# A change to a kernel

A Trainium2 kernel in Tile. Each change is traced through the code before it is run; then its result is given, and at the end why.

## The inputs

From the reference program:

~~~python
D_MODEL = 1024
BATCH = 1
SEQ = 512
DEPTH = 1
DEC_BATCH = 8
DEC_SEQ = 4
PAST_LEN = 2048
PAGE_SIZE = 128
D_MIX = D_MODEL
D_ATTN = D_MIX // 2
D_GMLP = D_MIX - D_ATTN
HEAD_DIM = 64
N_HEADS = D_ATTN // HEAD_DIM
N_KV = 2
GQA = N_HEADS // N_KV
WINDOW = 128
ROPE_THETA = 10000.0
CHUNK = 128
G_DIM = 64
G_HEADS = D_GMLP // G_DIM
D_FF = 2816
EPS = 1e-6
Q_W = N_HEADS * HEAD_DIM
KV_W = N_KV * HEAD_DIM
D_IN = Q_W + 2 * KV_W + 2 * D_GMLP
kernel_name = "hymba_swa_sink_gmlp_macaron_step"
_first_inputs = setup_inputs
_narrow_inputs = setup_inputs
~~~

The reference program's inputs, by name, type and shape:

~~~text
x_prompt: float32 [1, 512, 1024]
x_sample: float32 [8, 4, 1024]
cache_k_win: float32 [1, 8, 128, 2, 64]
cache_v_win: float32 [1, 8, 128, 2, 64]
norm_ffn1: float32 [1, 1024]
ffn1_gate: float32 [1, 1024, 2816]
ffn1_up: float32 [1, 1024, 2816]
ffn1_down: float32 [1, 2816, 1024]
norm_mix: float32 [1, 1024]
w_in: float32 [1, 1024, 1792]
attn_sinks: float32 [1, 8]
gmlp_v_norm: float32 [1, 512]
gmlp_w_s: float32 [1, 8, 128, 128]
gmlp_b_s: float32 [1, 8, 128]
norm_attn_out: float32 [1, 512]
norm_gmlp_out: float32 [1, 512]
w_out: float32 [1, 1024, 1024]
norm_ffn2: float32 [1, 1024]
ffn2_gate: float32 [1, 1024, 2816]
ffn2_up: float32 [1, 1024, 2816]
ffn2_down: float32 [1, 2816, 1024]
norm_final: float32 [1024]
~~~

## The kernel

This version passes the check below. Parts that the changes do not touch are left out, as marked.

~~~python
import numpy as np
import concourse.bass as bass
import concourse.tile as tile
from concourse import mybir
F32 = mybir.dt.float32
F32R = mybir.dt.float32r
AF = mybir.ActivationFunctionType
ALU = mybir.AluOpType
PSUM = bass.MemoryType.PSUM
D = 1024
ND = 8
DFF = 2816
NF = 22
NP = 512
NSMP = 32
# ... lines 16 to 24 stand in the diff
        self.tc = tc
        self.nc = tc.nc
        self.a = a
        self.side = []
        self.credit = 0.0
        self.n3 = 0
# ... lines 31 to 36 left out
    def _advance(self):
        g = self.side[0][0]
        try:
            self.side[0][1] = next(g)
        except StopIteration:
            self.side.pop(0)
    def drain(self):
        while self.side:
            self._advance()
        self.credit = 0.0
    def add_side(self, gen, first=0.0):
        if not self.side:
            self.credit = 0.0
        self.side.append([gen, first])
    def defer(self, holder, fn):
        self.deferred.append(fn)
        self.flush(holder, 2)
    def flush(self, holder, keep=0):
        while self.deferred and ("R" in holder or len(self.deferred) > keep):
            if "R" not in holder:
                self.drain()
            self.deferred.pop(0)()
    def stream(self, units):
        self.units = units
        self.pieces = []
        for ui, (ap, nk) in enumerate(units):
            for c in range(2):
                self.pieces.append((ui, c, nk))
        self.raw = {}
        self.w = {}
# ... lines 67 to 90 stand in the diff
    def conv_lo(self, parts=1):
        i = self.next_lo
        if i >= len(self.pieces):
            return
        self.next_lo += 1
        w = self.pieces[i][2] * 128 // parts
        l = self.p_w.tile([128, 1024], F32R, tag="wl", name=f"wl{i}")
        for j in range(parts):
            s = slice(j * w, (j + 1) * w)
            self.nc.vector.tensor_tensor(l[:, s], self.raw[i][:, s], self.w[i][0][:, s], op=ALU.subtract)
        self.w[i][1] = l
        del self.raw[i]
        self.load_one()
    def conv_step(self):
        self.conv_lo()
        self.conv_hi()
    def gemm_T(self, acc, piece, off, rhs_h, rhs_l, order, gs=(0, 1)):
        mm = self.nc.tensor.matmul
        wh, wl = self.w[piece]
        n = len(order)
        for i, k in enumerate(order):
            ws = slice((off + k) * 128, (off + k) * 128 + 128)
            first, last = i == 0, i == n - 1
# ... lines 114 to 121 left out
    def acc(self, name, three=False):
        if three:
            self.n3 += 1
            if self.n3 % 3 == 0:
                return self.p_sp.tile([128, 2, 512], F32, tag="sp", name=name)
        return self.p_acc.tile([128, 2, 512], F32, tag="acc", name=name)
# ... lines 128 to 134 stand in the diff
            t0 = min(s * 128, NT - 128)
            nc.tensor.matmul(pss[:, s:s + 1], ss[:, t0:t0 + 128], self.ones[:, 0:1], start=True, stop=True)
# ... lines 137 to 143 stand in the diff
        dg = self.p_st.tile([128, 5, 128], F32, tag="sq", name=f"dg_{tag}")
# ... lines 145 to 151 stand in the diff
        nc.tensor.matmul(b1[:, 0:128], self.ones, dg[:, 4, :], start=True, stop=True)
        R = self.p_st.tile([128, NT], F32, tag="R", name=f"R_{tag}")
# ... lines 154 to 160 stand in the diff
            return
        n = x_ap.shape[-1]
# ... lines 163 to 176 stand in the diff
            v = (lambda t: self.g2(t)) if len(gs) == 2 else (lambda t: t)
            src = ad[:, :, :HT] if len(gs) == 2 else ad[:, gs[0], :HT]
            nc.vector.scalar_tensor_tensor(out=v(xm), in0=src, scalar=0.5, in1=v(xm), op0=ALU.mult, op1=ALU.add)
        groups = [(0,), (1,)] if last and final else [(0, 1)]
        for gs in groups:
            for m in range(ND):
# ... lines 183 to 186 left out
                if last:
                    if final:
                        final(m, gs[0])
                    else:
                        post(m)
                if nf > 4 or m % 2:
                    self.conv_step()
# ... lines 194 to 204 stand in the diff
                    self.conv_step()
                    s = p_f.tile([128, NT], F32, tag="s", name=f"s{tag}_{f}")
                    def ev_gate(ag=ag, s=s):
                        nc.vector.tensor_tensor(self.g2(s), ag[:, :, :HT], self.g2(holder["R"]), op=ALU.mult)
# ... lines 209 to 219 left out
                        nc.vector.tensor_tensor(s, s, holder["R"], op=ALU.mult)
# ... lines 221 to 224 left out
                self.flush(holder)
                self.down(tag, ci, f0, nf, pc, H, post, final)
                pc += ND if nf > 4 else ND // 2
        return pc
    def rh(self, k):
# ... lines 230 to 239 stand in the diff
        tc = self.tc
        a = self.a
        mm = nc.tensor.matmul
        g2 = self.g2
        from contextlib import ExitStack
        scratch = ExitStack()
# ... lines 246 to 259 stand in the diff
            gv = pm.tile([128, 5, 512], F32, name="gv")
# ... lines 261 to 267 stand in the diff
                nm, es, sm, mm_, rd = (st[:, i, :nh] for i in range(5))
                nc.vector.tensor_tensor(mm_, mx, sink, op=ALU.max)
                nc.vector.tensor_scalar(nm, mm_, -1.0, None, op0=ALU.mult)
                nc.vector.tensor_tensor(es, sink, mm_, op=ALU.subtract)
                nc.scalar.activation(es, es, AF.Exp)
                for h in range(nh):
                    nc.scalar.activation(so[:, h, :w], so[:, h, :w], AF.Exp, bias=nm[:, h:h + 1],
                                         accum_out=sm[:, h:h + 1])
                return st
            def norms(so, st, nh, w):
# ... lines 278 to 280 left out
                for h in range(nh):
                    nc.vector.tensor_scalar(so[:, h, :w], so[:, h, :w], rd[:, h:h + 1], None, op0=ALU.mult)
            def scores(n, jp):
                q0 = n * 128
# ... lines 285 to 291 stand in the diff
                for g in range(2):
# ... lines 293 to 300 stand in the diff
                        nc.vector.tensor_tensor_reduce(so[:, h, :w], sp[:, g, jj * 256:jj * 256 + w],
                                                       maskp[:, 256 - w:256], scale=0.125, scalar=-3.0e38,
                                                       op0=ALU.add, op1=ALU.max, accum_out=mx[:, h:h + 1])
            def probs(n):
                so, mx, w = S[n]
                S["st", n] = exps(so, mx, sinkb, 8, w, n)
            def pnorm(n):
                so, mx, w = S[n]
                norms(so, S["st", n], 8, w)
            def transp(n, kb, g):
                so, mx, w = S[n]
                tp = self.p_ms.tile([128, 512], F32, tag=("tr", "po")[g], name=f"tp{n}_{kb}_{g}")
# ... lines 313 to 318 left out
            def pv(n):
                nkb = S[n][2] // 128
                po = self.p_ms.tile([128, 512], F32, tag="tr", name=f"po{n}")
                for kb in range(nkb):
                    for g in range(2):
                        mm(po[g * 64:(g + 1) * 64, :], vt[:, n - nkb + 1 + kb, g * 64:(g + 1) * 64],
# ... lines 325 to 348 stand in the diff
                    nc.vector.tensor_tensor_reduce(so[:, g, :], sr[:, g, 0:160], masks, scale=0.125,
                                                   scalar=-3.0e38, op0=ALU.add, op1=ALU.max,
                                                   accum_out=mx[:, g:g + 1])
                S["s"] = (so, exps(so, mx[:, 0:2], self.cols[:, 40:42], 2, 160, "s"))
            def sample_T():
                so, st = S["s"]
                norms(so, st, 2, 160)
                tp = self.p_ms.tile([128, 512], F32, tag="tr", name="tps")
# ... lines 357 to 363 left out
            def sample_pv():
                t = S["sPT"]
                po = self.p_ms.tile([128, 512], F32, tag="po", name="pos")
                for g in range(2):
                    gs = slice(g * 64, g * 64 + 64)
# ... lines 369 to 374 left out
            def k_out():
                tp = self.p_ms.tile([128, 512], F32, tag="po", name="tpk")
                nc.tensor.transpose(tp[:, 0:128], kT[:, 384:512], self.ident)
                nc.tensor.transpose(tp[0:32, 128:256], kT[:, NP:NT], self.ident)
                ko = t544("ko")[:, 0:256].rearrange("p (g k) -> p g k", g=2)
                nc.vector.tensor_copy(ko[:, 0, :], tp[:, 0:128])
                nc.vector.tensor_copy(ko[0:32, 1, :], tp[0:32, 128:256])
                nc.gpsimd.dma_start(out=a["kwp"], in_=ko[:, 0, :])
# ... lines 383 to 388 stand in the diff
                        nc.tensor.transpose(tp[:, s * 128:(s + 1) * 128], vT[:, s * 128:(s + 1) * 128], self.ident)
                    nc.vector.tensor_copy(vt, tp.rearrange("p (s d) -> p s d", s=4))
                    return
                tp = self.p_ms.tile([128, 512], F32, tag="po", name="tpvs")
                nc.tensor.transpose(tp[0:32, 0:128], vT[:, NP:NT], self.ident)
                nc.vector.tensor_copy(vs, tp[0:32, 0:128])
# ... lines 395 to 481 stand in the diff
                yield 500.0
                v_out(1)
                yield 800.0
                sample_scores2()
                yield 800.0
# ... lines 487 to 496 left out
                pnorm(0)
                yield 2000.0
                for n in range(4):
                    for kb in range(S[n][2] // 128):
# ... lines 501 to 514 stand in the diff
                        yield 300.0
                        scores(n + 2, 0)
# ... lines 517 to 549 stand in the diff
                if i == 0:
# ... lines 551 to 577 stand in the diff
            def tok_gemm(out, s, p):
                t0, tn = s * 128, (128 if s < 4 else 32)
                for k in range(ND):
                    wh, wl = self.w[p + k // 4]
                    ws = slice((k % 4) * 256, (k % 4) * 256 + 256)
                    oo = out[:tn, 0, 0:256]
                    xh, xl = self.xh[:, k, t0:t0 + tn], self.xl[:, k, t0:t0 + tn]
                    mm(oo, xh, wh[:, ws], start=(k == 0), stop=False)
# ... lines 586 to 600 stand in the diff
            for j in range(4):
                ac = self.acc(f"zu{j}")
                self.gemm_T(ac, pc, 0, self.rh, self.rl, range(ND))
                pc += 1
                nc.vector.tensor_tensor(g2(u[:, j, :]), ac[:, :, :HT], g2(R), op=ALU.mult)
                S["u", j] = 1
# ... lines 607 to 612 stand in the diff
            self.xo = [0, 1, 2, 3, 8, 9, 10, 11]
            for half in range(2):
# ... lines 615 to 623 stand in the diff
                    if m % 2:
                        self.conv_step()
                    def ev_a(m=m, ac=ac):
# ... lines 627 to 642 stand in the diff
        a = self.a
# ... lines 644 to 650 stand in the diff
                    units.append((a[f"wd{l}_{ci}"][mp], nf if nf > 4 else 2 * nf))
            if l == 1:
                for i in range(7):
                    units.append((a["win"][i], 8))
# ... lines 655 to 658 left out
        with ExitStack() as ctx:
# ... lines 660 to 666 left out
            self.p_ms = pool("ms", 1, space=PSUM)
            ctx.enter_context(tc.manual_schedule())
            self.x = self.p_c.tile([128, ND, NT], F32, name="x")
            self.xh = self.p_c.tile([128, 12, NT], F32R, name="xh")
            self.xl = self.p_c.tile([128, 12, NT], F32R, name="xl")
# ... lines 672 to 684 stand in the diff
            nc.vector.memset(self.ones, 1.0)
            self.mhalf = self.p_c.tile([128, 6], F32, name="mhalf")
# ... lines 687 to 710 stand in the diff
                if k == 4:
                    self.conv_hi()
# ... lines 713 to 726 stand in the diff
                if m == ND - 1:
                    gen = self.final_norm(ss3, g)
                    if g == 0:
                        self.add_side(gen, 1500.0)
                    else:
                        self.drain()
# ... lines 733 to 735 left out
    def final_norm(self, ss, g):
# ... lines 737 to 739 left out
        pss = self.p_ms.tile([128, 512], F32, tag="tr", name=f"pssf{g}")
        for s, o in enumerate(offs):
            nc.tensor.matmul(pss[:, s:s + 1], ss[:, t0 + o:t0 + o + 128], self.ones[:, 0:1], start=True, stop=True)
        var = self.p_st.tile([128, 6], F32, tag="var", name=f"varf{g}")
# ... lines 744 to 746 left out
        dg = self.p_st.tile([128, 5, 128], F32, tag="sq", name=f"dgf{g}")
# ... lines 748 to 750 left out
        pR = self.p_ms.tile([128, 512], F32, tag="po", name=f"pRf{g}")
# ... lines 752 to 754 left out
        for m in range(ND):
            xm = self.x[:, m, t0:t0 + HT]
# ... lines 757 to 761 left out
def _tables():
# ... lines 763 to 769 left out
    mask_p = np.where((dist >= 0) & (dist < 128), 0.0, -1e30).astype(np.float32)
# ... lines 771 to 775 left out
    mask_s = np.concatenate([c1, c2], axis=1).astype(np.float32)
    return rope.astype(np.float32), mask_p, mask_s
def _arrange(i):
# ... lines 779 to 781 left out
    xt = np.concatenate([f["x_prompt"][0], f["x_sample"].reshape(NSMP, D)]).T
    d["x"] = C(xt.reshape(ND, 128, NT).transpose(1, 0, 2))
    for l in (1, 2):
        g = f[f"ffn{l}_gate"][0].reshape(ND, 128, NF, 128)
        u = f[f"ffn{l}_up"][0].reshape(ND, 128, NF, 128)
# ... lines 787 to 793 stand in the diff
            else:
                t = t.reshape(nf, 128, 2, 2, 2, 128)
                d[f"wd{l}_{ci}"] = C(t.transpose(2, 1, 3, 4, 0, 5).reshape(2, 128, 2, 2 * nf * 128))
    w = f["w_in"][0]
    q, k, v, u, gv = np.split(w, [512, 640, 768, 1280], axis=1)
# ... lines 799 to 804 left out
    wo = np.stack([wa, wo[512:]]).reshape(2, 4, 128, 2, 2, 2, 128)
    d["wout"] = C(wo.transpose(0, 3, 2, 4, 5, 1, 6).reshape(4, 128, 2, 1024))
    col = lambda n: f[n].reshape(-1, 128).T
    ga = f["norm_attn_out"].reshape(2, 4, 64).transpose(1, 0, 2).reshape(4, 128).T
# ... lines 809 to 815 stand in the diff
                           vc.transpose(1, 0, 2, 3).reshape(128, 8, 128)], axis=1))
    d["kc"] = C(kc.reshape(8, 128, 128))
    d["vcr"] = C(vc.reshape(8, 128, 128))
    d["gvg"] = C(f["gmlp_v_norm"].reshape(1, 512))
    ws = f["gmlp_w_s"][0]
    d["wst"] = C(ws.transpose(2, 0, 1))
    wss = np.zeros((8, 4, 8, 8, 4), np.float32)
# ... lines 823 to 857 left out
~~~

## The check

Each version is built for the chip and then run in the instruction-level simulator with its race detector on. The run must end, and the outputs must be finite and agree with the reference within bounds. A version can fail by a data race, a semaphore race, a deadlock, NaN or inf, wrong values, a read of memory that it has not written, or a refusal by the build. The simulator fills memory that was never written with NaN and refuses most reads of bytes that still belong to an earlier tile. Tile gives a tile its slot at its first write; tiles of one tag take their slots in the order in which the code first writes them, while other ready work may be reordered; a deadlock over slots is found when the kernel is built.

## Change 1, to the kernel above

~~~diff
--- before.py
+++ after.py
@@ -16,9 +16,9 @@
 NT = NP + NSMP
 HT = NT // 2
 EPS = 1e-6
-CHUNKS = [(0, 6), (6, 6), (12, 6), (18, 4)]
+CHUNKS = {1: [(0, 4), (4, 6), (10, 6), (16, 6)], 2: [(0, 6), (6, 6), (12, 6), (18, 4)]}
 P_MM = 113.4
-RAW_BUFS = 5
+RAW_BUFS = 4
 W_BUFS = 5
 class Prog:
     def __init__(self, tc, a):
@@ -67,24 +67,38 @@
         self.next_load = 0
         self.next_hi = 0
         self.next_lo = 0
-    def load_one(self, parts=1):
+        self.late = {}
+    def load_one(self, parts=1, between=None):
         i = self.next_load
         if i >= len(self.pieces):
             return
         self.next_load += 1
+        if i in self.late:
+            self.late[i]()
         ui, c, nk = self.pieces[i]
         t = self.p_raw.tile([128, 1024], F32, tag="raw", name=f"raw{i}")
         w = nk * 128 // parts
         for j in range(parts):
             self.nc.sync.dma_start(out=t[:, j * w:(j + 1) * w], in_=self.units[ui][0][:, c, j * w:(j + 1) * w])
+            if between:
+                between(j)
         self.raw[i] = t
-    def conv_hi(self, parts=1):
+    def conv_part(self, i, j, parts):
+        w = self.pieces[i][2] * 128 // parts
+        s = slice(j * w, (j + 1) * w)
+        h, l = self.w[i]
+        self.nc.scalar.activation(h[:, s], self.raw[i][:, s], AF.Copy)
+        self.nc.vector.tensor_tensor(l[:, s], self.raw[i][:, s], h[:, s], op=ALU.subtract)
+    def conv_hi(self, parts=1, now=True):
         i = self.next_hi
         if i >= len(self.pieces):
             return
         self.next_hi += 1
         w = self.pieces[i][2] * 128 // parts
         h = self.p_w.tile([128, 1024], F32R, tag="wh", name=f"wh{i}")
+        if not now:
+            self.w[i] = [h, self.p_w.tile([128, 1024], F32R, tag="wl", name=f"wl{i}")]
+            return
         for j in range(parts):
             self.nc.scalar.activation(h[:, j * w:(j + 1) * w], self.raw[i][:, j * w:(j + 1) * w], AF.Copy)
         self.w[i] = [h, None]
@@ -128,7 +142,7 @@
     @staticmethod
     def g2(ap):
         return ap.rearrange("p (g n) -> p g n", g=2)
-    def rstat(self, ss, n, tag, holder):
+    def rstat(self, ss, n, tag, holder, wait=2700.0):
         nc = self.nc
         pss = self.p_ms.tile([128, 8], F32, tag="tr", name=f"pss_{tag}")
         for s in range(5):
@@ -137,7 +151,7 @@
         nc.tensor.matmul(pss[0:32, 5:6], ss[:, NP:NT], self.ones[:, 0:1], start=True, stop=True)
         var = self.p_st.tile([128, 6], F32, tag="var", name=f"var_{tag}")
         rs = self.p_st.tile([128, 6], F32, tag="rs", name=f"rs_{tag}")
-        nc.gpsimd.memset(var[:, 5:6], 1.0)
+        nc.vector.memset(var[:, 5:6], 1.0)
         nc.vector.tensor_scalar(var[:, 0:5], pss[:, 0:5], 1.0 / n, EPS, op0=ALU.mult, op1=ALU.add)
         nc.vector.tensor_scalar(var[0:32, 5:6], pss[0:32, 5:6], 1.0 / n, EPS, op0=ALU.mult, op1=ALU.add)
         nc.gpsimd.tensor_tensor(rs, var, self.mhalf, op=ALU.pow)
@@ -145,7 +159,7 @@
         nc.vector.tensor_tensor(dg, self.ident[:, None, :].to_broadcast([128, 5, 128]),
                                 rs[:, 0:5][:, :, None].to_broadcast([128, 5, 128]), op=ALU.mult)
         holder["rs"] = rs
-        yield 3600.0
+        yield wait
         b0 = self.p_ms.tile([128, 512], F32, tag="tr", name=f"rb0_{tag}")
         b1 = self.p_ms.tile([128, 512], F32, tag="po", name=f"rb1_{tag}")
         nc.tensor.matmul(b0, self.ones, dg[:, 0:4, :], start=True, stop=True)
@@ -154,7 +168,7 @@
         nc.scalar.copy(R[:, 0:NP], b0)
         nc.vector.tensor_copy(R[:, NP:NT], b1[:, 96:128])
         holder["R"] = R
-    def sq_acc(self, x_ap, ss, first, tag):
+    def sq_acc(self, x_ap, ss, first, tag, eng=None):
         nc = self.nc
         if first:
             nc.scalar.activation(ss, x_ap, AF.Square)
@@ -163,14 +177,14 @@
         sq = self.p_st.tile([128, 5, 128], F32, tag="sq", name=f"sq_{tag}")
         sq = sq.rearrange("p a b -> p (a b)")[:, 0:n]
         nc.scalar.activation(sq, x_ap, AF.Square)
-        nc.vector.tensor_tensor(ss, ss, sq, op=ALU.add)
+        (eng or nc.vector).tensor_tensor(ss, ss, sq, op=ALU.add)
     def split_gain(self, x_ap, gcol, hi, lo):
         nc = self.nc
-        nc.vector.tensor_scalar(hi, x_ap, gcol, None, op0=ALU.mult)
+        nc.scalar.activation(hi, x_ap, AF.Copy, scale=gcol)
         nc.vector.scalar_tensor_tensor(out=lo, in0=x_ap, scalar=gcol, in1=hi, op0=ALU.mult, op1=ALU.subtract)
     def down(self, tag, ci, f0, nf, pc, H, post, final):
         nc = self.nc
-        last = ci == len(CHUNKS) - 1
+        last = ci == 3
         def add_half(ad, m, gs):
             lo, hi = gs[0] * HT, gs[-1] * HT + HT
             xm = self.x[:, m, lo:hi]
@@ -194,11 +208,11 @@
     def ffn(self, tag, piece0, holder, post, final=None):
         nc = self.nc
         tc = self.tc
-        st = {}
+        chunks = CHUNKS[1 if tag == "a" else 2]
         with tc.tile_pool(name=f"h_{tag}", bufs=1) as p_h, tc.tile_pool(name=f"f_{tag}", bufs=2) as p_f:
             H = {}
             pc = piece0
-            for ci, (f0, nf) in enumerate(CHUNKS):
+            for ci, (f0, nf) in enumerate(chunks):
                 for f in range(f0, f0 + nf):
                     ag = self.acc(f"ag{tag}_{f}", True)
                     self.gemm_T(ag, pc, 0, self.rh, self.rl, range(ND))
@@ -230,10 +244,20 @@
         return self.xh[:, self.xo[k], :]
     def rl(self, k):
         return self.xl[:, self.xo[k], :]
-    def post_norm(self, gains, ss, tag):
+    def post_norm(self, gains, ss, tag, lag=0):
+        def hi(m):
+            self.nc.scalar.activation(self.rh(m), self.x[:, m, :], AF.Copy, scale=gains[:, m:m + 1])
+            self.sq_acc(self.x[:, m, :], ss, m == 0, f"{tag}{m}", self.nc.gpsimd)
+        def lo(m):
+            self.nc.vector.scalar_tensor_tensor(out=self.rl(m), in0=self.x[:, m, :], scalar=gains[:, m:m + 1],
+                                                in1=self.rh(m), op0=ALU.mult, op1=ALU.subtract)
         def f(m):
-            self.split_gain(self.x[:, m, :], gains[:, m:m + 1], self.rh(m), self.rl(m))
-            self.sq_acc(self.x[:, m, :], ss, m == 0, f"{tag}{m}")
+            hi(m)
+            if m >= lag:
+                lo(m - lag)
+            if m == ND - 1:
+                for i in range(ND - lag, ND):
+                    lo(i)
         return f
     def mix(self, pc, hold):
         nc = self.nc
@@ -246,14 +270,18 @@
         with tc.tile_pool(name="mx", bufs=1) as pm, tc.tile_pool(name="mxr", bufs=2) as pr, scratch:
             pb = scratch.enter_context(tc.tile_pool(name="mxb", bufs=2))
             def big(name):
-                return pb.tile([128, 2304], F32, tag="big", name=name)
+                return pb.tile([128, 2048], F32, tag="big", name=name)
             rC, rS, maskp, masks, sinkb = self.pre
-            kcv = big("kcv")[:, 0:2048].rearrange("p (i b s) -> p i b s", i=2, b=8)
+            kcv = big("kcv").rearrange("p (i b s) -> p i b s", i=2, b=8)
             nc.gpsimd.dma_start(out=kcv, in_=a["kcv"])
             kct, vc = kcv[:, 0], kcv[:, 1]
             qT = pm.tile([128, 4, NT], F32, name="qT")
             yT = qT
-            qs = pm.tile([128, 8, 4, 4], F32, name="qs")
+            qs = pm.tile([128, 2, 8, 4, 4], F32, name="qs")
+            nc.gpsimd.memset(qs, 0.0)
+            KH = pm.tile([128, 2, NP], F32R, name="KH")
+            KL = pm.tile([128, NP], F32R, name="KL")
+            Q = (self.xh, self.xl)
             kT = pm.tile([128, NT], F32, name="kT")
             vt = pm.tile([128, 4, 128], F32, name="vt")
             vs = pm.tile([32, 128], F32, name="vs")
@@ -261,7 +289,7 @@
             u = pm.tile([128, 4, NT], F32, name="u")
             ssa = self.p_st.tile([128, NT], F32, tag="ss", bufs=1, name="ssa")
             def t544(name):
-                return pr.tile([128, NT], F32, tag="t", bufs=5, name=name)
+                return pr.tile([128, NT], F32, tag="t", bufs=4, name=name)
             S = {}
             def exps(so, mx, sink, nh, w, key):
                 st = pr.tile([128, 5, 8], F32, tag="smst", bufs=2, name=f"st{key}")
@@ -285,7 +313,7 @@
                 k0 = max(0, q0 - 128)
                 w = q0 + 128 - k0
                 if jp == 0:
-                    S[n] = (big(f"so{n}")[:, 0:2048].rearrange("p (h s) -> p h s", h=8),
+                    S[n] = (big(f"so{n}").rearrange("p (h s) -> p h s", h=8),
                             pr.tile([128, 8], F32, tag="mx", name=f"mx{n}"), w)
                 so, mx, w = S[n]
                 sp = self.p_sp.tile([128, 2, 512], F32, tag="sp", name=f"sp{n}_{jp}")
@@ -293,8 +321,9 @@
                     gs = slice(g * 64, g * 64 + 64)
                     for jj in range(2):
                         j = jp * 2 + jj
-                        mm(sp[:, g, jj * 256:jj * 256 + w], qT[gs, j, q0:q0 + 128], kT[gs, k0:k0 + w],
-                           start=True, stop=True)
+                        o = sp[:, g, jj * 256:jj * 256 + w]
+                        mm(o, Q[g][:, 8 + j, q0:q0 + 128], KH[:, g, k0:k0 + w], start=True, stop=False)
+                        mm(o, Q[g][gs, 8 + j, q0:q0 + 128], KL[gs, k0:k0 + w], start=False, stop=True)
                 for g in range(2):
                     for jj in range(2):
                         h = g * 4 + jp * 2 + jj
@@ -325,24 +354,21 @@
                            S["PT", n, kb, g], start=(kb == 0), stop=(kb == nkb - 1))
                 nc.vector.tensor_copy(yT[:, :, n * 128:(n + 1) * 128], po.rearrange("p (j q) -> p j q", j=4))
             def sample_scores1():
-                qsv = qs.rearrange("p b j t -> p (b j t)")
                 sp = self.p_sp.tile([128, 2, 512], F32, tag="sp", name="sps")
+                qsv = qs.rearrange("p g b j t -> p g b (j t)")
                 for b in range(8):
-                    for g in range(2):
-                        gs = slice(g * 64, g * 64 + 64)
-                        mm(sp[:, g, b * 16:(b + 1) * 16], kct[gs, b, :], qsv[gs, b * 16:(b + 1) * 16],
-                           start=True, stop=True)
-                sT = t544("sT")[:, 0:256].rearrange("p (g k) -> p g k", g=2)
-                nc.scalar.copy(sT, sp[:, :, 0:128])
-                S["sT"] = sT
+                    mm(sp[:, 0, b * 32:(b + 1) * 32], kct[:, b, :], qsv[:, :, b, :], start=True, stop=True)
+                sT = t544("sT")[:, 0:256].rearrange("p (g b k) -> p g b k", g=2, b=8)
+                nc.scalar.copy(sT, sp[:, 0, 0:256].rearrange("p (b g k) -> p g b k", b=8, g=2))
+                S["sT"] = sT.rearrange("p g b k -> p g (b k)")
             def sample_scores2():
-                qsv = qs.rearrange("p b j t -> p (b j t)")
+                qsv = qs.rearrange("p g b j t -> p g (b j t)")
                 sT = S["sT"]
                 sr = self.p_sp.tile([128, 2, 512], F32, tag="sp", name="srow")
                 for g in range(2):
                     gs = slice(g * 64, g * 64 + 64)
                     nc.tensor.transpose(sr[:, g, 0:128], sT[:, g, :], self.ident)
-                    mm(sr[:, g, 128:160], qsv[gs, :], kT[gs, NP:NT], start=True, stop=True)
+                    mm(sr[:, g, 128:160], qsv[gs, g, :], kT[gs, NP:NT], start=True, stop=True)
                 so = t544("sos")[:, 0:320].rearrange("p (g k) -> p g k", g=2)
                 mx = pr.tile([128, 8], F32, tag="mx", name="mxs")
                 for g in range(2):
@@ -383,6 +409,7 @@
                 for b in range(8):
                     nc.gpsimd.dma_start(out=a["kws"][b, 124:128, :], in_=ko[b * 4:(b + 1) * 4, 1, :])
             def v_out(part):
+                vT = vt_["T"]
                 if part == 0:
                     tp = self.p_ms.tile([128, 512], F32, tag="tr", name="tpv")
                     for s in range(4):
@@ -395,87 +422,82 @@
                 nc.gpsimd.dma_start(out=a["vwp"], in_=vt[:, 3, :])
                 for b in range(8):
                     nc.gpsimd.dma_start(out=a["vws"][b, 124:128, :], in_=vs[b * 4:(b + 1) * 4, :])
-            def y_sq(src, ss, tag):
-                for i in range(4):
-                    self.sq_acc(src[:, i, :], ss, i == 0, f"{tag}{i}")
             def y_split():
                 for i in range(4):
-                    self.split_gain(yT[:, i, :], self.cols[:, 32 + i:33 + i], self.xh[:, 8 + i, :],
-                                    self.xl[:, 8 + i, :])
-            def y_apply(o, src, gcol, hd):
-                R = hd["R"]
-                def lo(i):
-                    nc.vector.tensor_tensor(self.xl[:, o + i, :], src[:, i, :], self.xh[:, o + i, :],
-                                            op=ALU.subtract)
-                for i in range(4):
-                    nc.vector.scalar_tensor_tensor(out=src[:, i, :], in0=src[:, i, :], scalar=gcol[:, i:i + 1],
-                                                   in1=R, op0=ALU.mult, op1=ALU.mult)
-                    nc.scalar.activation(self.xh[:, o + i, :], src[:, i, :], AF.Copy)
-                    if i:
-                        lo(i - 1)
-                lo(3)
+                    g, hi, lo = self.cols[:, 32 + i:33 + i], self.xh[:, 8 + i, :], self.xl[:, 8 + i, :]
+                    nc.vector.tensor_scalar(hi, yT[:, i, :], g, None, op0=ALU.mult)
+                    nc.vector.scalar_tensor_tensor(out=lo, in0=yT[:, i, :], scalar=g, in1=hi, op0=ALU.mult,
+                                                   op1=ALU.subtract)
             def gv_act():
                 nc.gpsimd.memset(ssv, 1.0)
                 for s in range(5):
                     tn = 128 if s < 4 else 32
                     nc.scalar.activation(gv[:tn, s, :], gv[:tn, s, :], AF.Gelu_apprx_tanh)
+            def gv_sq():
                 for s in range(5):
                     tn = 128 if s < 4 else 32
                     sqv = t544(f"sqv{s}")
-                    nc.scalar.activation(sqv[:tn, 0:512], gv[:tn, s, :], AF.Square, accum_out=ssv[:tn, s:s + 1])
-            def gv_norm(wts):
-                nc.vector.tensor_scalar(ssv, ssv, 1.0 / 512, EPS, op0=ALU.mult, op1=ALU.add)
+                    nc.vector.tensor_tensor_reduce(sqv[:tn, 0:512], gv[:tn, s, :], gv[:tn, s, :], scale=1.0, scalar=0.0,
+                                                   op0=ALU.mult, op1=ALU.add, accum_out=ssv[:tn, s:s + 1])
+            def gv_norm():
+                nc.gpsimd.tensor_scalar(ssv, ssv, 1.0 / 512, EPS, op0=ALU.mult, op1=ALU.add)
                 nc.gpsimd.tensor_tensor(rv, ssv, self.mhalf, op=ALU.pow)
                 for s in range(5):
                     tn = 128 if s < 4 else 32
-                    nc.vector.scalar_tensor_tensor(out=gv[:tn, s, :], in0=gv[:tn, s, :], scalar=rv[:tn, s:s + 1],
-                                                   in1=wts["gvg"][:tn, :], op0=ALU.mult, op1=ALU.mult)
-                nc.gpsimd.dma_start(out=a["gvp"], in_=gv[:, 3, :])
-                nc.gpsimd.dma_start(out=a["gvs"], in_=gv[:32, 4, :])
+                    nc.vector.tensor_scalar(gv[:tn, s, :], gv[:tn, s, :], rv[:tn, s:s + 1], None, op0=ALU.mult)
+            def gv_out(wts):
+                for s, tn, n in ((3, 128, "gvp"), (4, 32, "gvs")):
+                    t = t544(n)[:, 0:512]
+                    nc.gpsimd.tensor_tensor(t[:tn, :], gv[:tn, s, :], wts["gvg"][:tn, :], op=ALU.mult)
+                    nc.gpsimd.dma_start(out=a[n], in_=t[:tn, :])
             def spatial_weights():
                 t = big("sgw")
                 w = {"gvg": t[:, 0:512], "wst": t[:, 512:1536].rearrange("p (h t) -> p h t", h=8),
                      "bst": t[:, 1536:2048].rearrange("p (i t) -> p i t", i=4),
-                     "wss": t[0:32, 2048:2304].rearrange("p (h t) -> p h t", h=8)}
-                nc.gpsimd.dma_start(out=w["gvg"], in_=a["gvg"].to_broadcast([128, 512]))
-                nc.gpsimd.dma_start(out=w["wst"], in_=a["wst"])
-                nc.gpsimd.dma_start(out=w["wss"], in_=a["wss"])
+                     "wss": rC[0:32, 0:256].rearrange("p (h t) -> p h t", h=8)}
+                nc.sync.dma_start(out=w["gvg"], in_=a["gvg"].to_broadcast([128, 512]))
+                nc.sync.dma_start(out=w["wst"], in_=a["wst"])
+                nc.sync.dma_start(out=w["wss"], in_=a["wss"])
                 for e in range(2):
-                    nc.gpsimd.dma_start(out=w["bst"][e * 64:(e + 1) * 64],
+                    nc.sync.dma_start(out=w["bst"][e * 64:(e + 1) * 64],
                                         in_=a["bs"][e:e + 1].to_broadcast([64, 4, 128]))
                 for n, q in (("wst", 128), ("wss", 32)):
                     nc.gpsimd.affine_select(out=w[n], in_=w[n], pattern=[[0, 8], [1, q]], base=0,
                                             channel_multiplier=-1, compare_op=ALU.is_ge, fill=0.0)
                 return w
-            def spatial(w, mt, ssg):
-                for i in range(4):
-                    mp = self.p_ms.tile([128, 512], F32, tag="tr", name=f"mp{i}")
-                    msp = self.p_ms.tile([128, 512], F32, tag="po", name=f"msp{i}")
-                    for c in range(4):
-                        for e in range(2):
-                            h = 2 * i + e
-                            mm(mp[e * 64:(e + 1) * 64, c * 128:(c + 1) * 128], gv[:, c, h * 64:(h + 1) * 64],
-                               w["wst"][:, h, :], start=True, stop=True)
+            def spatial(w, i):
+                mp = self.p_ms.tile([128, 512], F32, tag="tr", name=f"mp{i}")
+                msp = self.p_ms.tile([128, 512], F32, tag="po", name=f"msp{i}")
+                for c in range(4):
                     for e in range(2):
                         h = 2 * i + e
-                        mm(msp[e * 64:(e + 1) * 64, 0:32], gv[0:32, 4, h * 64:(h + 1) * 64], w["wss"][:, h, :],
-                           start=True, stop=True)
-                    nc.vector.tensor_tensor(mt[:, i, 0:NP].rearrange("p (c t) -> p c t", c=4),
-                                            mp.rearrange("p (c t) -> p c t", c=4),
-                                            w["bst"][:, i:i + 1, :].to_broadcast([128, 4, 128]), op=ALU.add)
-                    nc.vector.tensor_tensor(mt[:, i, NP:NT].rearrange("p (b t) -> p b t", b=8),
-                                            msp[:, 0:32].rearrange("p (b t) -> p b t", b=8),
-                                            w["bst"][:, i:i + 1, 0:4].to_broadcast([128, 8, 4]), op=ALU.add)
-                    nc.vector.tensor_tensor(u[:, i, :], u[:, i, :], mt[:, i, :], op=ALU.mult)
-                    self.sq_acc(u[:, i, :], ssg, i == 0, f"g{i}")
-                    yield 1000.0
+                        mm(mp[e * 64:(e + 1) * 64, c * 128:(c + 1) * 128], gv[:, c, h * 64:(h + 1) * 64],
+                           w["wst"][:, h, :], start=True, stop=True)
+                for e in range(2):
+                    h = 2 * i + e
+                    mm(msp[e * 64:(e + 1) * 64, 0:32], gv[0:32, 4, h * 64:(h + 1) * 64], w["wss"][:, h, :],
+                       start=True, stop=True)
+                gc = self.cols[:, 42 + i:43 + i]
+                mt = kT
+                nc.vector.scalar_tensor_tensor(out=mt[:, 0:NP].rearrange("p (c t) -> p c t", c=4),
+                                               in0=mp.rearrange("p (c t) -> p c t", c=4), scalar=gc,
+                                               in1=w["bst"][:, i:i + 1, :].to_broadcast([128, 4, 128]),
+                                               op0=ALU.mult, op1=ALU.add)
+                nc.vector.scalar_tensor_tensor(out=mt[:, NP:NT].rearrange("p (b t) -> p b t", b=8),
+                                               in0=msp[:, 0:32].rearrange("p (b t) -> p b t", b=8), scalar=gc,
+                                               in1=w["bst"][:, i:i + 1, 0:4].to_broadcast([128, 8, 4]),
+                                               op0=ALU.mult, op1=ALU.add)
+                nc.vector.tensor_tensor(u[:, i, :], u[:, i, :], mt, op=ALU.mult)
+            def u_split(i, ssg):
+                self.split_gain(u[:, i, :], self.cols[:, 36 + i:37 + i], self.xh[:, 4 + i, :], self.xl[:, 4 + i, :])
+                self.sq_acc(u[:, i, :], ssg, i == 0, f"g{i}")
             def u_gelu(j):
                 nc.scalar.activation(u[:, j, :], u[:, j, :], AF.Gelu_apprx_tanh)
             def mixing():
                 sample_scores1()
                 yield 600.0
                 v_out(0)
-                yield 200.0
+                yield 500.0
                 k_out()
                 yield 500.0
                 scores(0, 0)
@@ -501,14 +523,12 @@
                         for g in range(2):
                             transp(n, kb, g)
                             yield 500.0
-                    if n < 3:
-                        probs(n + 1)
-                    else:
-                        gv_act()
-                        S["gelu"] = 1
-                        for j in range(4):
-                            if ("u", j) in S:
-                                u_gelu(j)
+                    if n == 3:
+                        break
+                    probs(n + 1)
+                    if n == 2:
+                        w = spatial_weights()
+                        gv_sq()
                     yield 500.0
                     pv(n)
                     if n < 2:
@@ -517,33 +537,54 @@
                         yield 1300.0
                         scores(n + 2, 1)
                         yield 1500.0
+                        if n == 1:
+                            gv_act()
                     else:
-                        yield 3000.0
-                    if n < 3:
-                        pnorm(n + 1)
+                        yield 2000.0
+                    pnorm(n + 1)
                     if n == 2:
-                        w = spatial_weights()
+                        gv_norm()
+                        for j in range(4):
+                            if ("u", j) in S:
+                                u_gelu(j)
+                        S["gelu"] = 1
                     yield 1500.0
+                spatial(w, 0)
+                yield 500.0
+                spatial(w, 1)
+                yield 500.0
+                pv(3)
                 y_split()
                 S["split"] = 1
-                y_sq(yT, ssa, "a")
-                gv_norm(w)
+                for i in range(4):
+                    self.sq_acc(yT[:, i, :], ssa, i == 0, f"a{i}", nc.gpsimd)
                 while "u" not in S:
                     yield 300.0
+                yield 3000.0
+                ssg = rS
+                ra = self.rstat(ssa, 512, "a", hold_a)
+                next(ra)
+                u_split(0, ssg)
+                u_split(1, ssg)
+                yield 2700.0
+                for _ in ra:
+                    pass
                 yield 1500.0
-                yield from self.rstat(ssa, 512, "a", hold_a)
-                mt = big("mt")[:, 0:2176].rearrange("p (i t) -> p i t", i=4)
-                ssg = self.p_st.tile([128, NT], F32, tag="ss", bufs=1, name="ssg")
-                yield from spatial(w, mt, ssg)
+                for i in (2, 3):
+                    spatial(w, i)
+                    u_split(i, ssg)
+                    yield 1500.0
+                S["spatial"] = 1
                 yield 2000.0
+                gv_out(w)
                 yield from self.rstat(ssg, 512, "g", hold_g)
-                y_apply(4, u, self.cols[:, 36:40], hold_g)
             ssv = pm.tile([128, 6], F32, name="ssv")
             rv = pm.tile([128, 6], F32, name="rv")
             hold_a = {}
             hold_g = {}
             CR, SR = rC, rS
-            vT = t544("vT")
+            pend = []
+            vt_ = {}
             kq = [("k", 0), ("q", 0), ("q", 1), ("q", 2), ("q", 3), ("v", 0)]
             def ev_z(i, kind, j, ac):
                 R = hold["R"]
@@ -551,27 +592,40 @@
                     nc.vector.tensor_tensor(CR, rC, R, op=ALU.mult)
                     nc.vector.tensor_tensor(SR, rS, R, op=ALU.mult)
                 if kind == "v":
+                    vT = vt_["T"] = t544("vT")
                     nc.vector.tensor_tensor(g2(vT), ac[:, :, :HT], g2(R), op=ALU.mult)
+                    split_z(*pend.pop())
                     return
                 rot = t544(f"rot{i}")
                 for b in range(4):
                     nc.scalar.copy(g2(rot[b * 32:(b + 1) * 32, :]), ac[(b ^ 1) * 32:(b ^ 1) * 32 + 32, :, :HT])
-                zc = t544(f"zc{i}")
+                if pend:
+                    split_z(*pend.pop())
+                zc = kT if kind == "k" else t544(f"zc{i}")
                 nc.vector.tensor_tensor(g2(zc), ac[:, :, :HT], g2(CR), op=ALU.mult)
                 nc.vector.tensor_tensor(rot, rot, SR, op=ALU.mult)
-                if kind == "k":
-                    nc.vector.tensor_tensor(kT, zc, rot, op=ALU.add)
-                else:
-                    nc.vector.tensor_tensor(qT[:, j, 0:NP], zc[:, 0:NP], rot[:, 0:NP], op=ALU.add)
-                    nc.vector.tensor_tensor(qs[:, :, j, :],
-                                            zc[:, NP:NT].rearrange("p (b t) -> p b t", b=8),
-                                            rot[:, NP:NT].rearrange("p (b t) -> p b t", b=8), op=ALU.add)
+                nc.vector.tensor_tensor(zc, zc, rot, op=ALU.add)
+                pend.append((kind, j, zc))
+            def split_z(kind, j, dst):
+                for g in range(2):
+                    own, oth = (slice(0, 64), slice(64, 128)) if g == 0 else (slice(64, 128), slice(0, 64))
+                    src = dst[own, 0:NP]
+                    if kind == "k":
+                        nc.scalar.copy(KH[own, g, :], src)
+                        nc.scalar.copy(KH[oth, g, :], src)
+                        nc.vector.tensor_tensor(KL[own, :], src, KH[own, g, :], op=ALU.subtract)
+                    else:
+                        qq = Q[g][:, 8 + j, 0:NP]
+                        nc.scalar.copy(qq[own, :], src)
+                        nc.vector.tensor_tensor(qq[oth, :], src, qq[own, :], op=ALU.subtract)
+                        nc.vector.tensor_copy(qs[own, g, :, j, :],
+                                              dst[own, NP:NT].rearrange("p (b t) -> p b t", b=8))
             for i, (kind, j) in enumerate(kq):
                 ac = self.acc(f"z{kind}{j}", True)
                 self.gemm_T(ac, pc, 0, self.rh, self.rl, range(ND))
                 pc += 1
+                self.defer(hold, lambda i=i, kind=kind, j=j, ac=ac: ev_z(i, kind, j, ac))
                 self.conv_step()
-                self.defer(hold, lambda i=i, kind=kind, j=j, ac=ac: ev_z(i, kind, j, ac))
             self.flush(hold)
             R = hold["R"]
             rs = hold["rs"]
@@ -586,15 +640,15 @@
                     mm(oo, xh, wl[:, ws], start=False, stop=False)
                     mm(oo, xl, wh[:, ws], start=False, stop=(k == ND - 1))
                     self.tick(3 * 107.0)
-            self.add_side(mixing(), 2000.0)
+            self.add_side(mixing(), 4000.0)
             for gh in range(2):
                 for s in range(5):
                     ac = self.acc(f"zg{gh}{s}")
                     tok_gemm(ac, s, pc)
                     tn, col = (128, rs[:, s:s + 1]) if s < 4 else (32, rs[0:32, 5:6])
-                    nc.vector.tensor_scalar(gv[:tn, s, gh * 256:(gh + 1) * 256], ac[:tn, 0, 0:256], col, None,
-                                            op0=ALU.mult)
-                self.conv_step()
+                    nc.scalar.activation(gv[:tn, s, gh * 256:(gh + 1) * 256], ac[:tn, 0, 0:256], AF.Copy, scale=col)
+                    if gh == 1 and s == 1:
+                        self.conv_step()
                 self.conv_step()
                 pc += 2
             S["gv"] = 1
@@ -607,6 +661,8 @@
                 if "gelu" in S:
                     u_gelu(j)
                 self.conv_step()
+                if j == 0:
+                    self.conv_step()
             S["u"] = 1
             while "split" not in S:
                 self._advance()
@@ -615,9 +671,8 @@
                 yo = 8 if half == 0 else 4
                 for m in range(ND):
                     if half == 1 and m == 0:
-                        self.drain()
-                        ss2 = self.p_st.tile([128, NT], F32, tag="ss", bufs=1, name="ss2")
-                        post = self.post_norm(self.cols[:, 16:24], ss2, "n3")
+                        while "spatial" not in S:
+                            self._advance()
                     ac = self.acc(f"o{half}{m}", True)
                     self.gemm_T(ac, pc + m // 2, (m % 2) * 4, lambda k: self.xh[:, yo + k, :],
                                 lambda k: self.xl[:, yo + k, :], range(4))
@@ -627,16 +682,24 @@
                         xm = self.x[:, m, :]
                         t = t544(f"oa{m}")
                         nc.vector.tensor_tensor(g2(t), ac[:, :, :HT], g2(hold_a["R"]), op=ALU.mult)
+                        nc.gpsimd.tensor_tensor(xm, xm, t, op=ALU.add)
+                    def ev_g(m=m, ac=ac):
+                        xm = self.x[:, m, :]
+                        t = t544(f"og{m}")
+                        if m == 0:
+                            S["ss2"] = self.p_st.tile([128, NT], F32, tag="ss", bufs=1, name="ss2")
+                            S["post"] = self.post_norm(self.cols[:, 16:24], S["ss2"], "n3", 1)
+                        nc.vector.tensor_tensor(g2(t), ac[:, :, :HT], g2(hold_g["R"]), op=ALU.mult)
                         nc.vector.tensor_tensor(xm, xm, t, op=ALU.add)
+                        S["post"](m)
                     if half == 0:
                         self.defer(hold_a, ev_a)
                     else:
-                        xm = self.x[:, m, :]
-                        nc.vector.tensor_tensor(g2(xm), ac[:, :, :HT], g2(xm), op=ALU.add)
-                        post(m)
-                self.flush(hold_a)
+                        self.defer(hold_g, ev_g)
+                self.flush((hold_a, hold_g)[half])
                 pc += 4
-        return pc, ss2
+            self.drain()
+        return pc, S["ss2"]
     def run(self):
         nc = self.nc
         tc = self.tc
@@ -644,7 +707,7 @@
         P = 128
         units = []
         for l in (1, 2):
-            for ci, (f0, nf) in enumerate(CHUNKS):
+            for ci, (f0, nf) in enumerate(CHUNKS[l]):
                 for f in range(f0, f0 + nf):
                     units.append((a[f"wgu{l}"][f], 8))
                 for mp in range(4 if nf > 4 else 2):
@@ -672,13 +735,10 @@
             self.xo = list(range(ND))
             self.cols = self.p_c.tile([128, 48], F32, name="cols")
             self.ident = self.p_c.tile([128, 128], F32, name="ident")
-            nc.scalar.dma_start(out=self.cols, in_=a["cols"])
-            self.load_one(2)
-            for k in range(ND):
-                nc.sync.dma_start(out=self.x[:, k, :], in_=a["x"][:, k, :])
-                if k == 3:
-                    self.load_one()
-            for _ in range(RAW_BUFS - 2):
+            nc.gpsimd.dma_start(out=self.cols, in_=a["cols"])
+            self.load_one(4, lambda j: [nc.sync.dma_start(out=self.x[:, k, :], in_=a["x"][:, k, :])
+                                        for k in ([j] if j < 3 else range(3, ND))])
+            for _ in range(RAW_BUFS - 1):
                 self.load_one()
             nc.gpsimd.dma_start(out=self.ident, in_=a["ident"])
             self.ones = self.p_c.tile([128, 128], F32, name="ones")
@@ -687,24 +747,28 @@
             nc.vector.memset(self.mhalf, -0.5)
             p_pre = pool("pre", 1)
             self.pre = []
-            for n, w in (("rope_c", NT), ("rope_s", NT), ("mask_p", 256), ("mask_s", 160), ("sinks", 8)):
-                t = p_pre.tile([128, w], F32, name=f"pre_{n}")
-                src = a["sinks"].to_broadcast([128, 8]) if n == "sinks" else a[n]
-                nc.gpsimd.dma_start(out=t, in_=src)
-                self.pre.append(t)
-            nc.gpsimd.dma_start(out=a["kws"][:, 0:124, :], in_=a["kc"][:, 4:128, :])
-            nc.gpsimd.dma_start(out=a["vws"][:, 0:124, :], in_=a["vcr"][:, 4:128, :])
+            def late():
+                for n, w in (("rope_c", NT), ("rope_s", NT), ("mask_p", 256), ("mask_s", 160), ("sinks", 8)):
+                    t = p_pre.tile([128, w], F32, name=f"pre_{n}")
+                    src = a["sinks"].to_broadcast([128, 8]) if n == "sinks" else a[n]
+                    nc.sync.dma_start(out=t, in_=src)
+                    self.pre.append(t)
+                nc.sync.dma_start(out=a["kws"][:, 0:124, :], in_=a["kc"][:, 4:128, :])
+                nc.sync.dma_start(out=a["vws"][:, 0:124, :], in_=a["vcr"][:, 4:128, :])
+            self.late = {14: late}
             ss = self.p_st.tile([128, NT], F32, tag="ss", bufs=1, name="ss0")
-            self.conv_hi(2)
+            self.conv_hi(4, False)
             for k in range(ND):
                 g = self.cols[:, k:k + 1]
+                if k < 4:
+                    self.conv_part(0, k, 4)
                 nc.scalar.activation(self.rh(k), self.x[:, k, :], AF.Copy, scale=g)
-                if k == 0:
-                    self.conv_lo(2)
                 nc.vector.scalar_tensor_tensor(out=self.rl(k), in0=self.x[:, k, :], scalar=g, in1=self.rh(k),
                                                op0=ALU.mult, op1=ALU.subtract)
-                if k == 4:
-                    self.conv_hi()
+            self.next_lo += 1
+            del self.raw[0]
+            self.load_one()
+            self.conv_hi()
             self.conv_lo()
             for k in range(ND):
                 self.sq_acc(self.x[:, k, :], ss, k == 0, f"n1{k}")
@@ -713,14 +777,14 @@
             self.conv_step()
             self.conv_step()
             h1 = {}
-            self.add_side(self.rstat(ss, D, "n1", h1), 9500.0)
+            self.add_side(self.rstat(ss, D, "n1", h1, 3600.0), 10500.0)
             ss1 = self.p_st.tile([128, NT], F32, tag="ss", bufs=1, name="ss1")
             pc = self.ffn("a", 0, h1, self.post_norm(self.cols[:, 8:16], ss1, "n2"))
             h2 = {}
-            self.add_side(self.rstat(ss1, D, "n2", h2), 4500.0)
+            self.add_side(self.rstat(ss1, D, "n2", h2), 4000.0)
             pc, ss2 = self.mix(pc, h2)
             h3 = {}
-            self.add_side(self.rstat(ss2, D, "n3", h3), 4500.0)
+            self.add_side(self.rstat(ss2, D, "n3", h3), 6000.0)
             ss3 = self.p_st.tile([128, NT], F32, tag="ss", bufs=1, name="ss3")
             def fin(m, g):
                 self.sq_acc(self.x[:, m, g * HT:(g + 1) * HT], ss3[:, g * HT:(g + 1) * HT], m == 0, f"fin{m}{g}")
@@ -787,7 +851,7 @@
         gu = np.stack([g, u])
         d[f"wgu{l}"] = C(gu.transpose(3, 2, 0, 1, 4).reshape(NF, 128, 2, ND * 128))
         dn = f[f"ffn{l}_down"][0].reshape(NF, 128, 4, 2, 128)
-        for ci, (f0, nf) in enumerate(CHUNKS):
+        for ci, (f0, nf) in enumerate(CHUNKS[l]):
             t = dn[f0:f0 + nf]
             if nf > 4:
                 d[f"wd{l}_{ci}"] = C(t.transpose(2, 1, 3, 0, 4).reshape(4, 128, 2, nf * 128))
@@ -809,7 +873,7 @@
     sk = f["attn_sinks"][0]
     sc = np.broadcast_to(sk.reshape(2, 1, 4, 1), (2, 8, 4, 4)).reshape(2, 128).T
     d["cols"] = C(np.concatenate([col("norm_ffn1"), col("norm_mix"), col("norm_ffn2"), col("norm_final"),
-                                  ga, col("norm_gmlp_out"), sc, np.zeros((128, 6), np.float32)], axis=1))
+                                  ga, col("norm_gmlp_out"), sc, col("gmlp_v_norm"), np.zeros((128, 2), np.float32)], axis=1))
     d["sinks"] = C(sk.reshape(1, 8))
     kc, vc = f["cache_k_win"][0], f["cache_v_win"][0]
     d["kcv"] = C(np.stack([kc.transpose(2, 3, 0, 1).reshape(128, 8, 128),
~~~

### Trace

1. Hunks in order.
- `CHUNKS` becomes a dict per FFN; `RAW_BUFS` 5 to 4 (tag "raw").
- `load_one` gains `late` and `between`; new `conv_part`; `conv_hi(now=False)` makes wh0 and wl0.
- `rstat`: memset moves to VectorE; pacing constants.
- `sq_acc` gains an engine; `split_gain` hi moves to ScalarE with `scale=gcol`; `last = ci == 3`.
- `post_norm` gains `lag`.
- `mix`: "big" shrinks to 2048, `qs` gains a g axis, new `KH`, `KL`, `Q`; tag "t" 5 to 4 slots.
- `scores`: two F32R matmuls per output in "sp".
- Sample scores rebuilt; `vT` taken from `vt_`.
- `gv_sq`, `gv_norm`, `gv_out`, `spatial(w, i)`, `u_split`; `wss` aliases `rC`, `mt` aliases `kT`, `ssg` aliases `rS`.
- `mixing` reordered; `ev_z` and `split_z`; `conv_step` moved; `ev_g` deferred.
- Prologue, `late` at piece 14; host `cols` gains `gmlp_v_norm` at 42:46.

2. Prologue ring. `load_one(4, ...)` plus 3 loads fill raw0 to raw3, 4 slots. `conv_part(0, k, 4)` for k = 0..3 covers 4 × 256 = 1024 columns of wh0 and wl0. raw4 follows the last read of raw0. `between` loads x chunks 0, 1, 2, then 3..7, so all eight arrive. FFN a loads well over 14 pieces, so `self.pre` is filled before `mix` unpacks it. Chunk 0 with nf = 4 takes `wd1_0` in the two-unit layout on host and device alike.

3. Are the xh/xl slots 8..11 free for Q? During the z, gv and u gemms `xo` is 0..7. `split_z` writes `Q[g][:, 8+j, 0:NP]`: own half hi, other half lo, all 128 partitions. `y_split` overwrites 8..11 after `pv(3)`, later in the code than `scores(3, 1)` (issued at n = 1). `u_split` writes slots 4..7 only past `while "u" not in S`.

4. Score arithmetic, g = 0. The first matmul contracts 128 rows: rows 0..63 give qh·kh, rows 64..127 give ql·kh, since `KH[oth, g]` copies the same k. The second contracts rows 0..63: qh·kl. For g = 1 the halves swap and `gs` = 64..127 picks qh and `KL[64:128]`. `pend` order: k is split in ev_z 1, q0 in ev_z 2, and q3 in the "v" branch, so all are written before `mixing`. In the lo subtract, `src` and `qq[own]` start on the same partition and only the output moves; the passing `rot` copies already shift partitions on ScalarE, and for VectorE the input rule is met.

5. PSUM in `scores`. `sp[:, g]` is one bank. jj = 0 opens and closes its group at columns 0..w before jj = 1 opens at 256, so the cleared bits cost no partial sum. The tiling is the suspicion. The old code gave each row half its own bank. The new sequence in bank 0 is K = 128 (rows 0..127), K = 64 (rows 0..63), K = 128, K = 64. In bank 1 it is K = 128, then K = 64 at rows 64..127, accumulating into the same columns. The Trainium skill, "PSUM — Partial Sum Buffer", states that different row tiles of one tiling mode must not write one bank at once. Here the two 64-row tiles of that mode still go to different banks: rows 0..63 only to bank 0, rows 64..127 only to bank 1. The full-array matmul shares rows with each 64-row one. The Trainium skill, "TensorE: Matmul & The Clock Gate", ties weight-load overlap to differing row groups and states that matmuls start and end in program order. That closes it mostly; a detector treating (0, 128 rows) and (64, 64 rows) as distinct tiles stays a residual risk.

6. Sample scores. `qs` is zeroed, then `qs[own, g]` is filled, so a 128-row contraction with `kct[:, b, :]` yields only group g. Output 8 × 32 = 256 columns in (b g k) order, regrouped to (g b k). The moving operand `qsv[:, :, b, :]` is [128, 2, 16].

7. Tag "t" with 4 slots. Writes: rot0, rot1, zc1, rot2, zc2, rot3, zc3, rot4, zc4, vT. zc2 is fifth and needs rot0, long done. rot3 needs one of rot1, zc1, rot2, zc2; rot1 is done. zc1 is read by `split_z` in ev_z 2, before zc3 is written. At most zc(i−1), rot(i), zc(i) are live. In `mixing`, vT lives to `v_out(1)`, sT to `sample_scores2`, ko to its DMA, sos to `sample_T`: four at most, and sos comes after `v_out(1)` has read vT. The lines of `transp` that allocate the PT tiles are left out, so their share of the ring cannot be counted. `gv_sq` writes five short-lived tiles between `transp(2, ·)` and `pv(2)`: if the four PT tiles of n = 2 were in tag "t", sqv0 would need a slot freed only by `pv(2)` on TensorE, which reads `vt` and PT and writes a "tr" tile. That "tr" slot depends on a copy issued before `gv_sq`, so no cycle forms.

8. Tag "big", 2 slots. so2 is made at n = 0, so3 at n = 1, sgw at n = 2 after `transp(2, ·)` has read so2. The DMA on the sync queue waits for those earlier-coded reads.

9. Aliases. `wss` overwrites `rC` after the last rope multiply and is rewritten by DMA under the same tile name. `mt = kT` is first written in `spatial(w, 0)`, after `k_out` and `sample_scores2`; `scores` no longer reads kT. `ssg = rS` is first written by `sq_acc` with `first`. Tile tracks each as a WAR on one tile.

10. Ordering of GELU and `spatial`. `gv_act` now runs at n = 1 and needs all gv evacuations coded. `S["gv"]` has no printed wait here; any such line is left out. Cost of the tok gemms: 10 × 8 × 321 = 25,680 credit. Yields before `gv_act`: 4000 + 600 + 500 + 500 + 500 + 800 + 800 + 2000, then n = 0 at about 1000 + 500 + 300 + 1300 + 1500 + 1500 = 6100, then n = 1 at 2000 + 500 + 300 + 2800 = 5600. That is 21,400 plus the unprinted yields of lines 487 to 496, so the margin rests on about 4,300 unseen. `spatial(w, 0)` and `(w, 1)` read u0, u1 before the wait on "u"; a further 1500 + 2000 + 500 + 2000 + 1500 + 2000 = 9,500 elapses, against the cost of two u gemms, whose tick lines are left out. Each u_j gets one GELU, by either branch.

11. gMLP values. The gain leaves gv and returns as `gc` = cols 42+i on output partitions e·64 + d, channel i·128 + p, matching `col("gmlp_v_norm")`; width 32 + 4 + 4 + 2 + 4 + 2 = 48. `gv_out` applies `gvg` for the outputs, SBUF only on GpSimd. R_g is now applied after the gemm in `ev_g`.

12. Deferred `ev_g`. With keep = 2 and `three=True`, the third defer would drain `mixing` if `hold_g["R"]` were still missing; here the ticks of half 0 already run `mixing` to its end, which sets `hold_g["R"]`. ss2 takes the single "ss" slot after rstat "a" read ssa. `post` writes slots 0..3 and 8..11, not 4..7 still read by half 1. With lag 1, lo(7) comes from the tail loop.

13. Piece supply. The gv phase drops from 4 to 3 `conv_step` calls and the u phase gains 1. The gh = 1 gemm needs two pieces after only one step, which the prologue lead of two extra steps can cover; the exact lead depends on unprinted lines.

14. Weighing. No printed line gives a certain fault. The riskiest new access is `spatial(w, 1)` reading `u[:, 1, :]` and `gv_act` reading gv on pacing alone; the credit sums make them plausible, helped by the first yield rising to 4000. Next are the mixed-row matmuls in "sp", closed by each half keeping its own bank. SBUF growth from KH, KL and qs is offset by the smaller raw, big and t rings. A pass is the likeliest outcome.

Verdict before the run: it passes the check (chance of passing: 62 in 100).

### Result

The version passed the check.

## Why change 1 passed

A near version deadlocked:

~~~text
DeadlockException: Deadlock detected!
Tile mt0_5560 (needed by I-5561, InstTensorScalarPtr from kernel.py::483) is waiting for a slot of tag 't' of pool 'mxr' (bufs=4); all of that tag's slots are held by PT3_0_0_5492, PT3_0_1_5505, PT3_1_0_5518, PT3_1_1_5531.
Tile po3_5573 (needed by I-5574, InstMatmult from kernel.py::353) is waiting for a slot of tag 'tr' of pool 'ms' (bufs=1); all of that tag's slots are held by mp0_5548.
Tile raw93_5658 (needed by I-5659, InstDMACopy from kernel.py::82) is waiting for a slot of tag 'raw' of pool 'raw' (bufs=4); all of that tag's slots are held by raw89_5306, raw90_5312, raw91_5433, raw92_5537.
[cut]
~~~

From that version to this one (the hunks that bear on the fault; one other is left out):

~~~diff
--- before.py
+++ after.py
@@ -466,31 +466,30 @@
                                             channel_multiplier=-1, compare_op=ALU.is_ge, fill=0.0)
                 return w
-            def spatial(w, ssg):
-                for i in range(4):
-                    mp = self.p_ms.tile([128, 512], F32, tag="tr", name=f"mp{i}")
-                    msp = self.p_ms.tile([128, 512], F32, tag="po", name=f"msp{i}")
-                    for c in range(4):
-                        for e in range(2):
-                            h = 2 * i + e
-                            mm(mp[e * 64:(e + 1) * 64, c * 128:(c + 1) * 128], gv[:, c, h * 64:(h + 1) * 64],
-                               w["wst"][:, h, :], start=True, stop=True)
+            def spatial(w, i):
+                mp = self.p_ms.tile([128, 512], F32, tag="tr", name=f"mp{i}")
+                msp = self.p_ms.tile([128, 512], F32, tag="po", name=f"msp{i}")
+                for c in range(4):
                     for e in range(2):
                         h = 2 * i + e
-                        mm(msp[e * 64:(e + 1) * 64, 0:32], gv[0:32, 4, h * 64:(h + 1) * 64], w["wss"][:, h, :],
-                           start=True, stop=True)
-                    gc = self.cols[:, 42 + i:43 + i]
-                    mt = t544(f"mt{i}")
-                    nc.vector.scalar_tensor_tensor(out=mt[:, 0:NP].rearrange("p (c t) -> p c t", c=4),
-                                                   in0=mp.rearrange("p (c t) -> p c t", c=4), scalar=gc,
-                                                   in1=w["bst"][:, i:i + 1, :].to_broadcast([128, 4, 128]),
-                                                   op0=ALU.mult, op1=ALU.add)
-                    nc.vector.scalar_tensor_tensor(out=mt[:, NP:NT].rearrange("p (b t) -> p b t", b=8),
-                                                   in0=msp[:, 0:32].rearrange("p (b t) -> p b t", b=8), scalar=gc,
-                                                   in1=w["bst"][:, i:i + 1, 0:4].to_broadcast([128, 8, 4]),
-                                                   op0=ALU.mult, op1=ALU.add)
-                    nc.vector.tensor_tensor(u[:, i, :], u[:, i, :], mt, op=ALU.mult)
-                    self.split_gain(u[:, i, :], self.cols[:, 36 + i:37 + i], self.xh[:, 4 + i, :], self.xl[:, 4 + i, :])
-                    self.sq_acc(u[:, i, :], ssg, i == 0, f"g{i}")
-                    yield 1000.0
+                        mm(mp[e * 64:(e + 1) * 64, c * 128:(c + 1) * 128], gv[:, c, h * 64:(h + 1) * 64],
+                           w["wst"][:, h, :], start=True, stop=True)
+                for e in range(2):
+                    h = 2 * i + e
+                    mm(msp[e * 64:(e + 1) * 64, 0:32], gv[0:32, 4, h * 64:(h + 1) * 64], w["wss"][:, h, :],
+                       start=True, stop=True)
+                gc = self.cols[:, 42 + i:43 + i]
+                mt = kT
+                nc.vector.scalar_tensor_tensor(out=mt[:, 0:NP].rearrange("p (c t) -> p c t", c=4),
+                                               in0=mp.rearrange("p (c t) -> p c t", c=4), scalar=gc,
+                                               in1=w["bst"][:, i:i + 1, :].to_broadcast([128, 4, 128]),
+                                               op0=ALU.mult, op1=ALU.add)
+                nc.vector.scalar_tensor_tensor(out=mt[:, NP:NT].rearrange("p (b t) -> p b t", b=8),
+                                               in0=msp[:, 0:32].rearrange("p (b t) -> p b t", b=8), scalar=gc,
+                                               in1=w["bst"][:, i:i + 1, 0:4].to_broadcast([128, 8, 4]),
+                                               op0=ALU.mult, op1=ALU.add)
+                nc.vector.tensor_tensor(u[:, i, :], u[:, i, :], mt, op=ALU.mult)
+            def u_split(i, ssg):
+                self.split_gain(u[:, i, :], self.cols[:, 36 + i:37 + i], self.xh[:, 4 + i, :], self.xl[:, 4 + i, :])
+                self.sq_acc(u[:, i, :], ssg, i == 0, f"g{i}")
             def u_gelu(j):
                 nc.scalar.activation(u[:, j, :], u[:, j, :], AF.Gelu_apprx_tanh)
@@ -551,7 +550,7 @@
                         S["gelu"] = 1
                     yield 1500.0
-                ssg = rS
-                sp = spatial(w, ssg)
-                next(sp)
+                spatial(w, 0)
+                yield 500.0
+                spatial(w, 1)
                 yield 500.0
                 pv(3)
~~~

The tightest place is tag "t", cut to `bufs=4`, at `spatial(w, 0)`, which now runs before `pv(3)`. For n = 3, `transp` makes 2 × 2 = 4 tiles. The message shows PT3_0_0, PT3_0_1, PT3_1_0 and PT3_1_1 holding all four "t" slots, and their reader is `pv(3)`.

The near version had `mt = t544(f"mt{i}")`. Tile mt0 (I-5561, likely the `scalar_tensor_tensor` with `scalar=gc` that reads `mp`) waits for a "t" slot. Until it runs, mp0 keeps the only "tr" slot, so po3 (I-5574) cannot be written and the PT3 tiles are never freed. The wait of raw93 is likely a consequence.

The rule comes from the message and the code: a tile waits at its first write until a slot of its tag is released. Tile found the cycle while building, so no program exists.

The passing version also takes mp0 before po3. `mt = kT` protects it: kT already has its memory, so the evacuation asks for no slot, mp0 and mp1 are released, and po3 follows. The readers of kT's keys, `split_z`, `k_out` and `sample_scores2`, come earlier in the code.

The mixed 128-row and 64-row matmuls into one "sp" bank are not settled for the chip (not run).

The trace in hindsight. The forecast was right, but the deciding place was not traced. Step 7 tested a full "t" ring against the "tr" slot only for `gv_sq` and `pv(2)`, never for `spatial(w, 0)` before `pv(3)`. Step 9 treated `mt = kT` as an alias, not as the line that avoids a fifth slot.



Steps 7, 10 and 13 rested on left-out lines. The message shows the PT tiles are in tag "t". The pass settles the pacing of `gv_act` and `spatial(w, 1)`, the piece supply, and that the detector accepts step 5's matmuls.

To carry over. When a change shrinks a tag's `bufs` or moves a block between a ring's writers and their reader, count the live tiles of that tag at each new allocation. Check whether the instruction asking for a slot also holds a one-slot PSUM tag that the freeing reader needs.
